# A change to a kernel

A Trainium2 kernel in raw Bass. Each change is traced through the code before it is run; then its result is given, and at the end why.

## The inputs

From the reference program:

~~~python
D_MODEL = 1024
BATCH = 1
SEQ = 512
DEPTH = 1
DEC_BATCH = 1
DEC_SEQ = 2048
PAST_LEN = 128
MIX_WIDTH = D_MODEL
FOURIER_WIDTH = D_MODEL // 2
N_FOURIER_GROUPS = 4
FOURIER_GROUP = FOURIER_WIDTH // N_FOURIER_GROUPS
HEAD_DIM = 64
N_HEADS = (MIX_WIDTH - FOURIER_WIDTH) // HEAD_DIM
N_KV_HEADS = 2
Q_PER_KV = N_HEADS // N_KV_HEADS
ATTN_WIDTH = N_HEADS * HEAD_DIM
KV_WIDTH = N_KV_HEADS * HEAD_DIM
IN_WIDTH = FOURIER_WIDTH + ATTN_WIDTH + 2 * KV_WIDTH
WINDOW = 128
BLOCK = 128
D_FF = 4 * D_MODEL
LN_EPS = 1e-5
DEEPNORM_ALPHA = (2.0 * DEPTH) ** 0.25
DEEPNORM_BETA = (8.0 * DEPTH) ** -0.25
NEG_BIG = -1e30
kernel_name = 'hymba_fnet_swa_alibi_deepnorm_encoder'
_drawn_inputs = setup_inputs
def setup_inputs(seed: int = 0) -> dict:
    key = jax.random.key(seed)
    ks = jax.random.split(key, 16)
    f32 = jnp.float32
    nrm = lambda k, shape, s: jax.random.normal(k, shape, f32) * s
    return {
        'x_prompt': nrm(ks[0], (BATCH, SEQ, D_MODEL), 1.0),
        'x_sample': nrm(ks[1], (DEC_BATCH, DEC_SEQ, D_MODEL), 1.0),
        'ln_emb_g': 1.0 + nrm(ks[2], (D_MODEL,), 0.02),
        'ln_emb_b': nrm(ks[3], (D_MODEL,), 0.02),
        'w_in': nrm(ks[4], (DEPTH, D_MODEL, IN_WIDTH), D_MODEL ** -0.5),
        'w_fourier': nrm(ks[5], (DEPTH, N_FOURIER_GROUPS, FOURIER_GROUP, FOURIER_GROUP), FOURIER_GROUP ** -0.5),
        'sink_logits': nrm(ks[6], (DEPTH, N_HEADS), 0.5),
        'w_out': nrm(ks[7], (DEPTH, MIX_WIDTH, D_MODEL), DEEPNORM_BETA * MIX_WIDTH ** -0.5),
        'ln_mix_g': 1.0 + nrm(ks[8], (DEPTH, D_MODEL), 0.02),
        'ln_mix_b': nrm(ks[9], (DEPTH, D_MODEL), 0.02),
        'w_ff1': nrm(ks[10], (DEPTH, D_MODEL, D_FF), D_MODEL ** -0.5),
        'w_ff2': nrm(ks[11], (DEPTH, D_FF, D_MODEL), DEEPNORM_BETA * D_FF ** -0.5),
        'ln_ffn_g': 1.0 + nrm(ks[12], (DEPTH, D_MODEL), 0.02),
        'ln_ffn_b': nrm(ks[13], (DEPTH, D_MODEL), 0.02),
    }
def setup_inputs(seed=0):
    import zlib
    import numpy as np
    out = dict(_drawn_inputs(seed))
    spreads = {}
    factors = {'ln_emb_b': 2.796,
     'sink_logits': 8.0,
     'ln_mix_g': 7.653,
     'ln_mix_b': 7.287,
     'ln_ffn_g': 8.284,
     'ln_ffn_b': 7.924}
    for name, (base, spread) in spreads.items():
        noise = np.random.default_rng([zlib.crc32(name.encode()), seed]).standard_normal(out[name].shape)
        drawn = base * np.exp(spread * noise) if base else spread * noise
        out[name] = __import__('jax').numpy.asarray(drawn.astype(out[name].dtype))
    for name, factor in factors.items():
        out[name] = (out[name] * factor).astype(out[name].dtype)
    return out
~~~

## The kernel

This version passes the check below. Parts that the changes do not touch are left out, as marked.

~~~python
import itertools
import math
from contextlib import ExitStack
import numpy as np
import concourse.bass as bass
from concourse import mybir
F32 = mybir.dt.float32
F32R = mybir.dt.float32r
ACT = mybir.ActivationFunctionType
ALU = mybir.AluOpType
P = 128
D = 1024
KT = D // P
# ... lines 14 to 18 left out
NT = TOK // P
# ... lines 20 to 38 left out
X_FIRST = 4
# ... lines 40 to 43 left out
UP_ORDER = (("P1", "A11", "B11"), ("P6", "S2", "T2"), ("P2", "A12", "B21"), ("P5", "S1", "T1"), ("P7", "S3", "T3"),
            ("P4", "A22", "T4"), ("P3", "S4", "B22"))
DOWN_ORDER = (("P1", "A11", "B11"), ("P6", "S2", "T2"), ("P2", "A12", "B21"), ("P7", "S3", "T3"), ("P5", "S1", "T1"),
# ... lines 47 to 49 left out
X_SLOT = {b: j for j, (_, _, b) in enumerate(UP_ORDER)}
# ... lines 51 to 55 left out
def split_mm(tensor, out, w_hi, w_lo, m_hi, m_lo, first, last, again=False):
    tensor.matmul(out, w_lo, m_hi, start=first, stop=False, skip_group_check=again)
    tensor.matmul(out, w_hi, m_lo, start=False, stop=False, skip_group_check=again)
    return tensor.matmul(out, w_hi, m_hi, start=False, stop=last, skip_group_check=again)
def keep_busy(tensor, out, a, b, n):
    for _ in range(n):
        tensor.matmul(out, a, b, start=True, stop=True)
class Phase:
    def __init__(self, nc, ctx, phase, held):
        self.nc, self.ctx, self.phase, self.held, self.used = nc, ctx, phase, held, []
# ... lines 66 to 70 left out
    def sb(self, name, shape, dt=F32):
        return self.ctx.enter_context(self.nc.sbuf_tensor(f"{self.phase}_{name}", shape, dt))
    def ps(self, name, shape):
        return self.ctx.enter_context(self.nc.psum_tensor(f"{self.phase}_{name}", shape, F32))
    def sem(self, name):
        self.used.append(self.nc.alloc_semaphore(f"{self.phase}_{name}"))
        return self.used[-1]
    def sems(self, name, n):
        return [self.sem(f"{name}{i}") for i in range(n)]
# ... lines 80 to 84 left out
        al = Phase(nc, ctx, "a", held)
        x_nrm = place[:, 0:TPG * D].rearrange("p (j c) -> p j c", j=TPG)
        xg_own, gain, shift = (place[:, (TPG + i) * D:(TPG + i + 1) * D] for i in range(3))
        w_raw = place[:, (TPG + 3) * D:]
        w_hi = al.sb("w_hi", [P, KT, IN_W], F32R)
        w_lo = al.sb("w_lo", [P, KT, IN_W], F32R)
# ... lines 91 to 97 left out
        mv = al.sb("mv", [P, TPG, 2])
        var_eps = al.sb("var_eps", [P, TPG])
        rstd = al.sb("rstd", [P, TPG])
        mhalf = al.sb("mhalf", [P, TPG])
        eps = al.sb("eps", [P, TPG])
        bank = al.ps("bank", [P, 8, 512])
# ... lines 104 to 110 left out
        x_first_ld = al.sems("x_first_ld", TPG)
        x_ld, x_free = al.sems("x_ld", TPG), al.sem("x_free")
        stats_done, var_done, rstd_done = al.sem("stats_done"), al.sem("var_done"), al.sem("rstd_done")
        ACT_TILES = (2, 3)
        sums_of = al.sb("sums", [P, 4])
# ... lines 116 to 484 left out
    first, middle = (u[:, :, at] if len(u.shape) == 3 else u[:, at:at + 1] for at in (0, size // 2))
# ... lines 486 to 489 left out
def fold_short(dve, u_short, half_fold, ends, bias):
# ... lines 491 to 498 left out
    to = u_short.rearrange("p i t -> p (i t)")[:, 0:1024].rearrange("p (k i s) -> p k i s", k=2, i=4)
    for kind in range(2):
        for tiles, op in parts:
            op = op if kind == 0 else {ALU.add: ALU.subtract, ALU.subtract: ALU.add}[op]
            last = dve.tensor_tensor(to[:, kind, tiles, :], halves[:, 0, tiles, :], halves[:, 1, tiles, :], op)
# ... lines 504 to 506 left out
    low, high = u
# ... lines 508 to 513 left out
def fourier(nc, held, proj_d, mixing, ident, u_short, sine_folds, short_table, tables, raw_tables, t_ld, folding, heads_d, stage_st,
            out_st, load_keys_values, load_queries):
    SHORT, LONG = (size for _, size in SEQS)
# ... lines 517 to 532 left out
    with ExitStack() as ctx:
        al = Phase(nc, ctx, "b", held)
# ... lines 535 to 544 left out
        mix = al.sb("mix", [P, NFG, 2, P])
        heads_more = [al.sb(f"heads{i}", [P, LONG]) for i in range(2)]
        bank = al.ps("bank", [P, 8, 512])
        u_cos0, u_flat = u_short, u_short.rearrange("p i t -> p (i t)")
        place = [u_flat, None, u_b[:], u_left[:, LONG:], u_left[:, 0:LONG], u_flat, u_a[:]]
# ... lines 550 to 555 left out
        mix_made, mix_done = al.sem("mix_made"), al.sem("mix_done")
# ... lines 557 to 574 left out
        def _(sp):
# ... lines 576 to 583 left out
            def load_left(cols, at, loaded):
                for g in range(NFG):
                    slot = 0 if g < 2 else 32
# ... lines 587 to 622 left out
        def _(dve):
# ... lines 624 to 637 left out
            def table_low(i):
                hi, lo = tables[2 + i]
# ... lines 640 to 804 left out
        def _(pe):
            def turn(n):
# ... lines 807 to 815 left out
            def sums(n, part):
# ... lines 817 to 820 left out
                hi, lo = z_hi[:, n % 2, part, :], z_lo[:, n % 2, part, :]
                def product(b, at, w, row0, table, col, first, last):
                    t_hi, t_lo = table
                    return split_mm(pe, bank[:, b, at:at + w], hi[:, row0:row0 + P], lo[:, row0:row0 + P],
                                    t_hi[:, col:col + w], t_lo[:, col:col + w], first, last)
# ... lines 826 to 893 left out
def attend(nc, held, bias_d, ident, operands, load_queries, heads_d, fourier_st, ot_st, load_w_out, load_first_heads):
# ... lines 895 to 901 left out
    with ExitStack() as ctx:
        al = Phase(nc, ctx, "c", held)
        k_raw, vt_raw, q_raw, snk, k_ld, v_ld, q_ld, snk_in = operands
# ... lines 905 to 1116 left out
        def _(pe):
            def scores(b, s, h, kbs):
# ... lines 1119 to 1126 left out
                out, keys = sc[:, h % 2, 0:w], bass.ds((b + (kbs[0] - 1)) * P, w)
# ... lines 1128 to 1130 left out
            def turn(b, s, h, kbs):
# ... lines 1132 to 1148 left out
            def outputs(b, s):
                wait(pe, ot_done, b)
                pe.wait_ge(o_nrm_done, b + 1)
                flat = o_nrm[:, s, :, :].rearrange("p h d -> p (h d)")
# ... lines 1153 to 1183 left out
def shape_constants():
    out = {"ident": np.eye(P, dtype=np.float32)}
    turn = 2 * np.pi * (np.outer(np.arange(P), np.arange(P)) % P) / P
# ... lines 1187 to 1212 left out
    return {k: v.astype(np.float32) for k, v in out.items()}
def mix_rows(n):
    g, q, half = pair_of(n // 2)[0], pair_of(n // 2)[1], n % 2
# ... lines 1216 to 1233 stand in the diff
        stats = al.sb("stats", [P, 2, 2, 6])
        mv = al.sb("mv", [P, 2, 2])
        var_eps = al.sb("var_eps", [P, 2])
        rstd = al.sb("rstd", [P, 2])
        mix = al.ps("mix", [P, 2, 2, 512])
        turn = al.ps("turn", [P, 2, 2, 512])
        const_in, const_set = al.sem("const_in"), al.sem("const_set")
        w_hi_done, w_split = al.sem("w_hi_done"), al.sem("w_split")
# ... lines 1242 to 1248 stand in the diff
        block = al.block()
        @block.sync
        def _(sp):
            sp.dma_start(gain, ln_g.partition_broadcast(P)).then_inc(const_in, 16)
            sp.dma_start(shift, ln_b.partition_broadcast(P)).then_inc(const_in, 16)
# ... lines 1254 to 1270 stand in the diff
                pool.wait_ge(h_split, n - 1)
                pool.dma_start(h_raw[:, n % 2, :, :], heads_v[:, :, mix_rows(n)]).then_inc(h_ld[n % 2], 16)
            def load_x(n):
                pool.wait_ge(y_done, n - 1)
                pool.dma_start(xn[:, n % 2, :], xn_d[mix_rows(n), :]).then_inc(xn_ld[n % 2], 16)
# ... lines 1276 to 1298 left out
        def _(act):
# ... lines 1300 to 1304 left out
            def take_quarters(n):
# ... lines 1306 to 1312 left out
                else:
                    if q:
                        act.wait_ge(mixed_done, q)
                    act.copy(b12, turn[:, s, 0, :])
                    act.copy(mixed[:, q % 2, X_SLOT["B22"], :], turn[:, s, 1, :]).then_inc(quarters_done, 1)
            split_heads(0)
            for half in range(2):
                cols = slice(half * 512, (half + 1) * 512)
                for k in range(KT):
# ... lines 1322 to 1333 stand in the diff
                s = n % 2
                dve.wait_ge(h_hi_done, n + 1)
                dve.tensor_tensor(h_lo[:, s, :, :], h_raw[:, s, :, :], h_hi[:, s, :, :].bitcast(F32),
                                  ALU.subtract).then_inc(h_split, 1)
            def norm(n):
                s = n % 2
                dve.wait_ge(mix_done, n + 1)
# ... lines 1341 to 1344 left out
                for h in range(2):
                    cols = slice(h * 512, (h + 1) * 512)
                    add = dve.scalar_tensor_tensor(y[:, s, cols], xn[:, s, cols], ALPHA, mix[:, s, h, :],
                                                   ALU.mult, ALU.add)
                add.then_inc(y_done, 1)
                dve.drain()
                for h in range(2):
                    dve.bn_stats(stats[:, s, h, :], y[:, s, h * 512:(h + 1) * 512])
                dve.drain()
                dve.bn_aggr(mv[:, s, :], stats[:, s, :, :]).then_inc(stats_done, 1)
# ... lines 1355 to 1368 stand in the diff
                dve.wait_ge(quarters_done, 2 * q + 2)
                dve.tensor_tensor(m[:, X_SLOT["T1"], :], b12, m[:, X_SLOT["B11"], :], ALU.subtract)
                dve.tensor_tensor(m[:, X_SLOT["T3"], :], m[:, X_SLOT["B22"], :], b12, ALU.subtract)
                dve.drain()
                dve.tensor_tensor(m[:, X_SLOT["T2"], :], m[:, X_SLOT["B22"], :], m[:, X_SLOT["T1"], :], ALU.subtract)
# ... lines 1374 to 1379 stand in the diff
                for k in range(KT):
                    dve.wait_ge(w_hi_done, half * KT + k + 1)
                    dve.tensor_tensor(w_lo[:, k, cols], w_raw[k][:, cols], w_hi[:, k, cols].bitcast(F32),
                                      ALU.subtract).then_inc(w_split, 1)
            rest_of_heads(1)
            for n in range(NT):
# ... lines 1386 to 1395 stand in the diff
                s = n % 2
                for h in range(2):
                    cols = slice(h * 512, (h + 1) * 512)
                    for k in range(KT):
                        if h == 0 and k == 0:
                            pe.wait_ge(h_split, n + 1)
                            if n >= 2:
                                pe.wait_ge(y_done, n - 1)
                        if n == 0:
                            pe.wait_ge(w_split, h * KT + k + 1)
                        mm = split_mm(pe, mix[:, s, h, :], h_hi[:, s, k, :], h_lo[:, s, k, :],
                                      w_hi[:, k, cols], w_lo[:, k, cols], k == 0, k == KT - 1)
                mm.then_inc(mix_done, 1)
            def transpose(n):
                s = n % 2
                pe.wait_ge(x1_done, n + 1)
                if n >= 2:
                    pe.wait_ge(quarters_done, n - 1)
                for k in range(KT):
                    mm = pe.transpose(turn[:, s, k // 4, (k % 4) * P:(k % 4 + 1) * P],
                                      x1[:, s, k * P:(k + 1) * P], ident[:])
                mm.then_inc(turned, 1)
            pe.wait_ge(w_ld[0], 16)
# ... lines 1419 to 1451 stand in the diff
        c_done = {c: al.sem(f"c{c}_done") for c in (12, 21, 22)}
        c_read = {c: al.sem(f"c{c}_read") for c in (11, 12, 21, 22)}
        h_done = {c: al.sem(f"h{c}_done") for c in (11, 12, 21, 22)}
# ... lines 1455 to 1458 left out
        def pairs(eng, body):
            for g in range(len(UP_GROUPS)):
# ... lines 1461 to 1465 left out
                for p in range(NP - 4, NP - 1):
                    body(g, p, p % 2, False, False)
                body(g, NP - 1, 1, False, True)
        def x_slot(g, j, high):
            at, size = X_AT[g][j], 4 * UP_GROUPS[g][1]
            if high:
                flat = x_hi[:, at:at + size]
            elif at < X_FIRST * 1536:
                flat = x_first[:, at:at + size]
            else:
                flat = x_rest[:, at - X_FIRST * 1536:at - X_FIRST * 1536 + size]
            return flat.rearrange("p (q k c) -> p q k c", k=4, c=P)
        def near_end(g, p):
            return NP - p if isinstance(p, int) and g < LAST else 0
        @block.sync
        def _(sp):
# ... lines 1482 to 1489 left out
            def load_w_sums(p):
                sp.dma_start(w_sum[:], ws_d[bass.ds(p * P, P), :].rearrange("p (b c) -> p b c", b=4)
                             ).then_inc(w_sum_ld, 16)
# ... lines 1493 to 1504 left out
            def body(g, p, s, start, end):
# ... lines 1506 to 1526 left out
                elif g:
                    store_sums(g - 1, n - 1, NP - 1)
                for c in (11, 22, 21):
# ... lines 1530 to 1543 stand in the diff
                        pool.wait_ge(prod_done, (g * NP - 5) * NPROD if freed is None else (g * NP - 1) * NPROD + freed + 1)
                    pool.dma_start(x_slot(g, j, False).rearrange("p q k c -> p q (k c)"),
                                   xb_d[q:first_pair(g + 1), :, j, :].rearrange("q p c -> p q c")).then_inc(x_ld[j], 16)
        @block.vector
        def _(dve):
            def x_low(g, j):
                lo = x_slot(g, j, False)
                dve.wait_ge(x_hi_done, g * NPROD + j + 1)
                dve.tensor_tensor(lo.bitcast(F32R), lo, x_slot(g, j, True).bitcast(F32), ALU.subtract
                                  ).then_inc(x_split, 1)
            def w_sums(n, s, first):
# ... lines 1555 to 1562 left out
                dve.tensor_tensor(w_sum[:, 1, :], w_sum[:, 0, :], raw[:, 0, :], ALU.subtract)
                dve.drain()
                dve.tensor_tensor(w_sum[:, 3, :], raw[:, 1, :], w_sum[:, 1, :], ALU.subtract).then_inc(w_summed, 1)
            def wa_low_raw(n, s):
                dve.wait_ge(wa_hi_done, 2 * n + 1)
                return dve.tensor_tensor(wa_lo[:, s, 0:2, :], w_raw[s][:, 0:2, :], wa_hi[:, s, 0:2, :].bitcast(F32),
                                         ALU.subtract)
            def wa_low_sum(n, s):
                dve.wait_ge(wa_hi_done, 2 * n + 2)
                dve.tensor_tensor(wa_lo[:, s, 2:4, :], w_sum[:, 0:2, :], wa_hi[:, s, 2:4, :].bitcast(F32),
                                  ALU.subtract).then_inc(wa_split, 1)
            def wb_low(n, s):
                dve.wait_ge(wb_hi_done, n + 1)
                dve.tensor_tensor(wb_lo[:, 1:3, :], w_sum[:, 2:4, :], wb_hi[:, 1:3, :].bitcast(F32), ALU.subtract)
                dve.tensor_tensor(wb_lo[:, 0, :], w_raw[s][:, 2, :], wb_hi[:, 0, :].bitcast(F32), ALU.subtract
                                  ).then_inc(wb_split, 1)
            def h_sums(n, w):
                for c in h_done:
                    dve.wait_ge(h_done[c], n + 1)
                dve.wait_ge(h_sum_st, 16 * n + 16)
                dve.tensor_tensor(h_sum[:, 0, 0:w], h[:, 0, 1, 0:w], h[:, 1, 1, 0:w], ALU.add)
# ... lines 1584 to 1589 left out
            def body(g, p, s, start, end):
# ... lines 1591 to 1593 left out
                if near + 1 in X_EARLY[g]:
                    x_low(g + 1, X_EARLY[g][near + 1])
                if start and g == 0:
                    x_low(g, 2)
                    x_low(g, 3)
                elif start:
                    x_low(g, 5 - g)
                wb_low(n, s)
                dve.wait_ge(prod_done, n * NPROD + 2)
                dve.wait_ge(p1_done, n + 1)
                dve.wait_ge(c_read[12], n + 1)
                dve.tensor_tensor(u2[:, 0:w], bank[:, s, BANK["P6"], 0:w], p1[:, 0:w], ALU.add).then_inc(u2_done, 1)
                if start:
                    if g != 1:
                        x_low(g, 4)
# ... lines 1609 to 1629 left out
                dve.wait_ge(prod_done, n * NPROD + 6)
                dve.tensor_tensor(u3[:, 0:w], bank[:, s, BANK["P4"], 0:w], u3[:, 0:w], ALU.add
                                  ).then_inc(c_done[21], 1)
                if near == 1:
                    x_low(g + 1, 3 - g)
# ... lines 1635 to 1647 stand in the diff
            def x_high(g, j):
                act.wait_ge(x_ld[j], 16 * (g + 1))
                act.copy(x_slot(g, j, True), x_slot(g, j, False)).then_inc(x_hi_done, 1)
            def wa_high_raw(n, s):
                act.wait_ge(w_ld[s], (n - s) * 8 + 16)
                act.copy(wa_hi[:, s, 0:2, :], w_raw[s][:, 0:2, :]).then_inc(wa_hi_done, 1)
            def wa_high_sum(g, n, s):
                if g:
                    act.wait_ge(w_sum_ld, (n - NP) * 16 + 48)
                elif isinstance(n, int) and n < 2:
                    act.wait_ge(w_sum_ld, n * 16 + 16)
                else:
                    act.wait_ge(w_summed, n - 1)
                act.copy(wa_hi[:, s, 2:4, :], w_sum[:, 0:2, :]).then_inc(wa_hi_done, 1)
            def wa_high(g, n, s):
                wa_high_raw(n, s)
                wa_high_sum(g, n, s)
            def wb_high(n, s):
                act.copy(wb_hi[:, 1:3, :], w_sum[:, 2:4, :])
                act.copy(wb_hi[:, 0, :], w_raw[s][:, 2, :]).then_inc(wb_hi_done, 1)
            def relu(n, c, src, w):
                if c != 12:
                    act.wait_ge(h_st[c], 16 * n + 16)
                act.wait_ge(h_summed, n + 1)
                act.activation(h[:, c // 10 - 1, c % 10 - 1, 0:w], src, ACT.Relu).then_inc(c_read[c], 1)
            def square(n, c, w):
                dst = h[:, c // 10 - 1, c % 10 - 1, 0:w]
                act.wait_ge(c_read[c], n + 2)
# ... lines 1676 to 1680 left out
            def body(g, p, s, start, end):
                n, w = g * NP + p, UP_GROUPS[g][1]
                more = not (end and g == LAST)
                near = near_end(g, p)
# ... lines 1685 to 1690 stand in the diff
                    if g:
                        finish(n - 1, 12, u2[:, 0:UP_GROUPS[g - 1][1]], UP_GROUPS[g - 1][1])
                    if g != 1:
                        x_high(g, 4)
# ... lines 1695 to 1705 left out
                if near == 1:
                    x_high(g + 1, 4 - g)
                finish(n, 21, u3[:, 0:w], w)
                if more:
                    act.wait_ge(prod_done, n * NPROD + NPROD)
# ... lines 1711 to 1746 stand in the diff
                    elif prod == "P7":
                        pe.wait_ge(u2_done, n + 1)
                        pe.wait_ge(wb_split, n + 1)
                    elif prod == "P4":
# ... lines 1751 to 1753 left out
                    pe.wait_ge(x_split, g * NPROD + j + 1)
                    first = prod in ("P1", "P6", "P5", "P4")
                    out = bank[:, s, BANK[prod], 0:w].rearrange("p (q c) -> p q c", c=P)
                    side, i = W_SLOT[a]
                    for k in range(4):
                        cols = slice(k * P, (k + 1) * P)
                        hi, lo = (wb_hi[:, i, cols], wb_lo[:, i, cols]) if side else (wa_hi[:, s, i, cols],
                                                                                     wa_lo[:, s, i, cols])
# ... lines 1762 to 1769 stand in the diff
    raw = {"B11": 0, "B21": 2, "B22": 3}
    g, j, k = step
    size, col = UP_GROUPS[g][1], first_pair(g) * P
    _, a, b = DOWN_ORDER[j]
    sp.dma_start(slot[:, 512 - size:512], h_d[H_ORDER.index(a), k * P:(k + 1) * P, col:col + size]).then_inc(loaded, 16)
    src, at = (w2_d, raw[b]) if b in raw else (t_d, T_ORDER.index(b))
    sp.dma_start(slot[:, 512:1024], src[k * P:(k + 1) * P, at * 512:at * 512 + 512]).then_inc(loaded, 16)
def mlp_down(nc, held, x1_d, h_d, w2_d, t_d, ln_g, ln_b, out_d, raw_first, op_ld, last_pair):
    NK = FF // (2 * P)
    NPROD = len(DOWN_ORDER)
    NQ = max(half for _, half in UP_GROUPS) // P
    R = 8
# ... lines 1782 to 1789 left out
    with ExitStack() as ctx:
        al = Phase(nc, ctx, "e", held)
        gain = al.sb("gain", [P, D])
        shift = al.sb("shift", [P, D])
        raw_rest = al.sb("raw", [P, R - len(raw_first), 1024])
        raw = [*raw_first, *(raw_rest[:, s, :] for s in range(R - len(raw_first)))]
        hi = al.sb("hi", [P, R, 1024], F32R)
        lo = al.sb("lo", [P, R, 1024], F32R)
        acc = al.sb("acc", [P, 2, NQ, D])
        p1 = al.sb("p1", [P, NQ * 512])
        u2 = al.sb("u2", [P, NQ, 512])
        u3 = al.sb("u3", [P, NQ, 512])
# ... lines 1802 to 1804 left out
        mv = al.sb("mv", [P, 2 * NQ, 2])
        var_eps = al.sb("var_eps", [P, 2 * NQ])
        rstd = al.sb("rstd", [P, 2 * NQ])
        sums = al.sb("sums", [P, 2 * NQ])
        bank = al.ps("bank", [P, 2, 4, 512])
        const_in, const_set = al.sem("const_in"), al.sem("const_set")
        h, h_sum, h_st, h_sum_st = last_pair
        h_summed = al.sem("h_summed")
        hi_done, split, step_done = al.sem("hi_done"), al.sem("split"), al.sem("step_done")
        read = {name: al.sem(f"{name}_read") for name in ("P1", "P6", "P2", "P7", "P5", "P4", "P3")}
# ... lines 1815 to 1818 left out
        y_half, y_done = al.sem("y_half"), al.sem("y_done")
# ... lines 1820 to 1898 left out
        def _(act):
            def high(n):
# ... lines 1901 to 1928 left out
        def _(dve):
# ... lines 1930 to 1943 left out
            def evict(g, j, t):
                prod = DOWN_ORDER[j][0]
# ... lines 1946 to 1962 left out
            def residual(g, j, t):
                prod = DOWN_ORDER[j][0]
# ... lines 1965 to 2027 left out
        def _(pe):
# ... lines 2029 to 2031 left out
            def product(n, t):
                g, j, k = steps[n]
                prod = DOWN_ORDER[j][0]
                s = n % R
                tok = 512 - UP_GROUPS[g][1] + t * P
                if k == 0:
                    name, back = FREED[prod]
                    if g + back >= 0:
                        pe.wait_ge(read[name], first_pair(g + back) + min(t + 1, tiles(g + back)))
                return split_mm(pe, bank[:, (SET[prod] + g) % 2, t, :], hi[:, s, tok:tok + P], lo[:, s, tok:tok + P],
                                hi[:, s, 512:1024], lo[:, s, 512:1024], k == 0 and prod not in AGAIN, k == NK - 1,
                                prod in AGAIN)
# ... lines 2044 to 2056 left out
def build(nc, d, s, y):
    held = []
    with ExitStack() as ctx:
        ident = ctx.enter_context(nc.sbuf_tensor("ac_ident", [P, P], F32))
        snk = ctx.enter_context(nc.sbuf_tensor("c_snk", [P, NH], F32))
        ctx.enter_context(nc.sbuf_tensor("pad", [P, 24], F32))
        vt_raw = ctx.enter_context(nc.sbuf_tensor("c_vt_raw", [P, TOK], F32))
        wf = vt_raw[:, 0:NFG * P].rearrange("p (g d) -> p g d", d=P)
        chan = vt_raw[:, NFG * P:3 * NFG * P].rearrange("p (g i r) -> p g i r", i=2, r=P)
        q_raw = ctx.enter_context(nc.sbuf_tensor("c_q_raw", [P, 2, NH, P], F32))
        k_raw = ctx.enter_context(nc.sbuf_tensor("c_k_raw", [P, NKV, TOK], F32))
# ... lines 2068 to 2074 left out
        in_ld, snk_in, v_ld = (nc.alloc_semaphore(name) for name in ("b_in_ld", "c_snk_in", "c_v_ld"))
        k_ld = [nc.alloc_semaphore(f"c_k_ld{g}") for g in range(NG)]
# ... lines 2077 to 2119 left out
        with ExitStack() as stages:
            q_ld = [nc.alloc_semaphore(f"c_q_ld{slot}") for slot in range(2)]
# ... lines 2122 to 2131 left out
            def load_queries(pool, b, slot=None):
                slot = b if slot is None else slot
# ... lines 2134 to 2139 left out
            x_first = stages.enter_context(nc.sbuf_tensor("u_x_first", [P, X_FIRST * 1536], F32))
            keys = k_raw[:].rearrange("p v t -> p (v t)")
            w_raw = [tile.rearrange("p (b c) -> p b c", b=4) for tile in (
                vt_raw[:, 0:4 * 512], q_raw[:].rearrange("p s h t -> p (s h t)"))]
            small = (vt_raw[:, 4 * 512:5 * 512], keys[:, 8 * 512:9 * 512], keys[:, 9 * 512:10 * 512],
                     keys[:, 4 * 512:8 * 512].rearrange("p (f k c) -> p f k c", f=2, k=2),
# ... lines 2146 to 2151 stand in the diff
            def load_w_first(sp):
                for p in range(2):
                    sp.dma_start(w_raw[p], d["w_ff1"][p * P:(p + 1) * P, :].rearrange("p (b c) -> p b c", b=4)
                                 ).then_inc(w_ld[p], 16)
            def load_x_first(pool):
                for j in range(X_FIRST):
                    pool.dma_start(x_first[:, j * 1536:(j + 1) * 1536].rearrange("p (q c) -> p q c", q=3),
# ... lines 2159 to 2166 stand in the diff
                    for n in range(2):
                        pool.dma_start(h_raw[:, n, :, :], s["heads"].rearrange("(k p) t -> p k t", p=P)[:, :, mix_rows(n)]
                                       ).then_inc(h_ld[n], 16)
                        pool.dma_start(xn[:, n, :], s["x_norm"][mix_rows(n), :]).then_inc(xn_ld[n], 16)
                def load_w_out(sp):
                    for k in range(KT):
                        sp.dma_start(place[:, k * D:(k + 1) * D], d["w_out"][k * P:(k + 1) * P, :]
                                     ).then_inc(w_out_ld[k], 16)
# ... lines 2175 to 2181 stand in the diff
            raw_first = [tile.rearrange("p b c -> p (b c)")[:, half * D:(half + 1) * D] for tile in w_raw for half in range(2)]
# ... lines 2183 to 2190 stand in the diff
           w_ff1, w_ff2, ln_ffn_g, ln_ffn_b):
    import concourse.bacc as bacc
    from concourse.bass_utils import run_bass_kernel_spmd
# ... lines 2194 to 2215 left out
~~~

## The check

Each version is built for the chip and then run in the instruction-level simulator with its race detector on. The run must end, and the outputs must be finite and agree with the reference within bounds. A version can fail by a data race, a semaphore race, a deadlock, NaN or inf, wrong values, a read of memory that it has not written, or a refusal by the build. The simulator fills memory that was never written with NaN and refuses most reads of bytes that still belong to an earlier tile. The race detector takes semaphore waits and drains, with what follows from them, as order. Queue order serves between TensorE's matmuls and transposes, except in the row-tile case below; on another engine it does not order a compute instruction's write after an earlier compute instruction's read, whatever the distance. It also counts as data races, when nothing orders them, two engines on one PSUM bank and 32-partition quadrant, reads included; two matmuls from different row tiles of one tiling mode into one bank and quadrant; and two Pool instructions in which different Q7 cores both read or both write the same 16 partitions, the cores being counted from each operand's start partition. A wait on an engine's compute instruction covers its earlier compute instructions. Most reads of SBUF or PSUM bytes last written under another tensor's name are refused, padding included.

## Change 1, to the kernel above

~~~diff
--- before.py
+++ after.py
@@ -1216,18 +1216,25 @@
     tok0 = UP_GROUPS[g][0] + half * UP_GROUPS[g][1] + q * P
     return slice(tok0, tok0 + P)
 def mix_out(nc, held, xn_d, heads_d, ln_g, ln_b, ident, place, place2, w_ld, x1_d, xb_d, first_tiles, ot_st, mixed_st,
-            load_x_first, load_w_first):
+            load_x_first, load_w_first, ws_d, up_first, x1_st):
     with ExitStack() as ctx:
         al = Phase(nc, ctx, "d", held)
         gain, shift, b12 = place2[:, 0:D], place2[:, D:2 * D], place2[:, 2 * D:2 * D + 4 * P]
-        yg = place2[:, 2 * D + 4 * P:4 * D + 4 * P].rearrange("p (s c) -> p s c", s=2)
-        w_hi = al.sb("w_hi", [P, KT, D], F32R)
-        w_lo = al.sb("w_lo", [P, KT, D], F32R)
-        h_raw, xn, h_ld, xn_ld = first_tiles
-        h_hi = al.sb("h_hi", [P, 2, KT, P], F32R)
-        h_lo = al.sb("h_lo", [P, 2, KT, P], F32R)
+        heads_x, h_raw, xn, h_ld, xn_ld = first_tiles
+        heads_and_w = al.sb("heads_w", [P, 4 * KT * P + KT * D], F32R)
+        h_split_view = heads_and_w[:, 0:4 * KT * P].rearrange("p (s i k c) -> p s i k c", s=2, i=2, k=KT)
+        h_hi, h_lo = h_split_view[:, :, 0, :, :], h_split_view[:, :, 1, :, :]
+        w_hi = heads_and_w[:, 4 * KT * P:].rearrange("p (k c) -> p k c", k=KT)
+        w_lo_flat = al.sb("w_lo", [P, KT * D], F32R)
+        w_lo = w_lo_flat[:].rearrange("p (k c) -> p k c", k=KT)
+        x_first, w_raw_first, x_ld, w1_ld, w_sum_ld = up_first
+        x_hi_first = [heads_and_w[:, j * 1536:(j + 1) * 1536] for j in range(3)]
+        w_sum = heads_x[:, 1536:3584]
+        wa_hi_second, wa_hi_sum = w_lo_flat[:, 4096:4608], w_lo_flat[:, 4608:5632]
         y = al.sb("y", [P, 2, D])
         x1 = al.sb("x1", [P, 2, D])
+        wa_first = al.sb("wa_first", [P, 2, 512], F32R)
+        wa_first_hi, wa_first_lo = wa_first[:, 0, :], wa_first[:, 1, :]
         mixed = place[:, KT * D - 2 * 7 * 4 * P:].rearrange("p (s j c) -> p s j c", s=2, j=7)
         eps = al.sb("eps", [P, 1])
         mhalf = al.sb("mhalf", [P, 1])
@@ -1242,7 +1249,9 @@
         h_hi_done, h_split = al.sem("h_hi_done"), al.sem("h_split")
         mix_done, y_done = al.sem("mix_done"), al.sem("y_done")
         stats_done, var_done, rstd_done = al.sem("stats_done"), al.sem("var_done"), al.sem("rstd_done")
-        x1_done, x1_st = al.sem("x1_done"), al.sems("x1_st", 2)
+        x1_done = al.sem("x1_done")
+        x_first_hi, wa_first_done, x_first_split, wa_first_split = (al.sem(name) for name in (
+            "x_first_hi", "wa_first_done", "x_first_split", "wa_first_split"))
         turned, quarters_done, mixed_done = al.sem("turned"), al.sem("quarters_done"), al.sem("mixed_done")
         heads_v = heads_d.rearrange("(k p) t -> p k t", p=P)
         w_raw = [place[:, k * D:(k + 1) * D] for k in range(KT)]
@@ -1254,17 +1263,18 @@
             for n in range(NT):
                 sp.wait_ge(x1_done, n + 1)
                 sp.dma_start(x1_d[mix_rows(n), :], x1[:, n % 2, :]).then_inc(x1_st[n % 2], 16)
-                if n % 2 and n > 2:
+                if n % 2 and 2 < n < NT - 1:
                     q = n // 2 - 1
                     sp.wait_ge(mixed_done, q + 1)
                     sp.dma_start(xb_d[q], mixed[:, q % 2, :, :]).then_inc(mixed_st[q % 2], 16)
                 if n == 13:
                     load_w_first(sp)
-            sp.wait_ge(mixed_done, NT // 2)
-            sp.dma_start(xb_d[NT // 2 - 1], mixed[:, (NT // 2 - 1) % 2, :, :]).then_inc(mixed_st[(NT // 2 - 1) % 2], 16)
-            for s in range(2):
-                sp.wait_ge(x1_st[s], 16 * (NT // 2))
-            sp.wait_ge(mixed_st[0], 16 * (NT // 4))
+                if n == NT - 2:
+                    sp.wait_ge(mixed_done, NT // 2 - 1)
+                    sp.dma_start(xb_d[NT // 2 - 2], mixed[:, 0, :, :]).then_inc(mixed_st[0], 16)
+                    sp.wait_ge(y_done, NT)
+                    sp.dma_start(w_sum, ws_d[0:P, :]).then_inc(w_sum_ld, 16)
+            sp.wait_ge(x1_st[0], 16 * (NT // 2))
         @block.gpsimd
         def _(pool):
             def load_heads(n):
@@ -1322,12 +1332,25 @@
                     act.wait_ge(w_ld[k], 16)
                     act.copy(w_hi[:, k, cols], w_raw[k][:, cols]).then_inc(w_hi_done, 1)
             split_heads(1)
+            def x_high_first(j):
+                act.wait_ge(x_ld[j], 16)
+                act.copy(x_hi_first[j], x_first[:, j * 1536:(j + 1) * 1536]).then_inc(x_first_hi, 1)
             for n in range(2, NT):
                 split_heads(n)
                 if n > 2:
                     take_quarters(n - 3)
-            for n in range(NT - 3, NT):
+            act.wait_ge(w1_ld, 16)
+            act.copy(wa_first_hi, w_raw_first[:, 0:512]).then_inc(wa_first_done, 1)
+            act.wait_ge(mix_done, NT - 1)
+            x_high_first(0)
+            for n in range(NT - 3, NT - 1):
                 take_quarters(n)
+            act.wait_ge(mix_done, NT)
+            x_high_first(1)
+            act.copy(wa_hi_second, w_raw_first[:, 512:2 * 512])
+            x_high_first(2)
+            act.wait_ge(w_sum_ld, 16)
+            act.copy(wa_hi_sum, w_sum[:, 0:2 * 512])
         @block.vector
         def _(dve):
             def rest_of_heads(n):
@@ -1355,14 +1378,14 @@
                 dve.drain()
                 if n == 0:
                     dve.wait_ge(const_in, 32)
-                dve.scalar_tensor_tensor(yg[:, s, :], y[:, s, :], mv[:, s, 0:1], gain, ALU.subtract,
+                dve.scalar_tensor_tensor(y[:, s, :], y[:, s, :], mv[:, s, 0:1], gain, ALU.subtract,
                                          ALU.mult)
                 dve.drain()
                 dve.wait_ge(rstd_done, n + 1)
                 if n >= 2:
                     dve.wait_ge(turned, n - 1)
                     dve.wait_ge(x1_st[s], 16 * (n // 2))
-                dve.scalar_tensor_tensor(x1[:, s, :], yg[:, s, :], rstd[:, s:s + 1], shift, ALU.mult,
+                dve.scalar_tensor_tensor(x1[:, s, :], y[:, s, :], rstd[:, s:s + 1], shift, ALU.mult,
                                          ALU.add).then_inc(x1_done, 1)
             def mix_quarters(q):
                 m = mixed[:, q % 2, :, :]
@@ -1374,6 +1397,11 @@
                 dve.drain()
                 dve.tensor_tensor(m[:, X_SLOT["T4"], :], m[:, X_SLOT["B21"], :], m[:, X_SLOT["T2"], :], ALU.subtract
                                   ).then_inc(mixed_done, 1)
+            def x_low_first(j):
+                lo = x_first[:, j * 1536:(j + 1) * 1536]
+                dve.wait_ge(x_first_hi, j + 1)
+                dve.tensor_tensor(lo.bitcast(F32R), lo, x_hi_first[j].bitcast(F32), ALU.subtract
+                                  ).then_inc(x_first_split, 1)
             rest_of_heads(0)
             for half in range(2):
                 cols = slice(half * 512, (half + 1) * 512)
@@ -1386,10 +1414,15 @@
                 norm(n)
                 if n + 2 < NT:
                     rest_of_heads(n + 2)
-                if n % 2 == 0 and n >= 4:
-                    mix_quarters(n // 2 - 2)
-            mix_quarters(NT // 2 - 2)
-            mix_quarters(NT // 2 - 1)
+                if n % 2 and 2 < n < NT - 1:
+                    mix_quarters(n // 2 - 1)
+                if n == NT - 2:
+                    mix_quarters(NT // 2 - 2)
+                    x_low_first(0)
+                    dve.wait_ge(wa_first_done, 1)
+                    dve.tensor_tensor(wa_first_lo, w_raw_first[:, 0:512], wa_first_hi.bitcast(F32), ALU.subtract
+                                      ).then_inc(wa_first_split, 1)
+            x_low_first(1)
         @block.tensor
         def _(pe):
             def product(n):
@@ -1419,33 +1452,48 @@
             keep_busy(pe, turn[:, 0, 0, :], w_raw[0][:, 0:P], w_raw[0][:, 0:512], 2)
             product(0)
             product(1)
-            for n in range(2, NT):
+            for n in range(2, NT - 1):
                 product(n)
                 transpose(n - 2)
+            transpose(NT - 3)
+            product(NT - 1)
             transpose(NT - 2)
+            pe.wait_ge(y_done, NT - 1)
+            pe.wait_ge(x_first_split, 1)
+            pe.wait_ge(wa_first_split, 1)
+            x_hi, x_lo = (flat.rearrange("p (q k c) -> p q k c", k=4, c=P) for flat in (
+                x_hi_first[0], x_first[:, 0:1536].bitcast(F32R)))
+            first_out = mix[:, 0, 0, 0:3 * P].rearrange("p (q c) -> p q c", c=P)
+            for k in range(4):
+                cols = slice(k * P, (k + 1) * P)
+                split_mm(pe, first_out, wa_first_hi[:, cols], wa_first_lo[:, cols], x_hi[:, :, k, :], x_lo[:, :, k, :],
+                         k == 0, k == 3)
+            keep_busy(pe, mix[:, 0, 1, 0:3 * P], wa_first_hi[:, 0:P], x_hi[:, :, 0, :], 10)
             transpose(NT - 1)
-def mlp_up(nc, held, xb_d, w1_d, ws_d, h_d, first, xb_st, h_st, h_sum_st, load_down):
+def mlp_up(nc, held, xb_d, w1_d, ws_d, h_d, first, h_st, h_sum_st, load_down):
     NP = FF // (2 * P)
     NPROD = len(UP_ORDER)
     W_SLOT = {"A11": (0, 0), "A12": (0, 1), "S1": (0, 2), "S2": (0, 3), "A22": (1, 0), "S3": (1, 1), "S4": (1, 2)}
     BANK = {"P1": 0, "P2": 0, "P6": 1, "P7": 1, "P5": 2, "P3": 2, "P4": 3}
     with ExitStack() as ctx:
         al = Phase(nc, ctx, "u", held)
-        x_first, w_raw, x_first_ld, w_ld, (p1, u3, c22, h, h_sum) = first
+        x_first, w_raw, x_first_ld, w_ld, (p1, u3, c22, h, h_sum), w_sum_ld, mix_st, x1_st, late = first
         x_rest = al.sb("x_rest", [P, X_ARENA - X_FIRST * 1536])
+        w_sum = al.sb("w_sum", [P, 4, 512])
+        u2 = al.sb("u2", [P, 512])
         x_hi = al.sb("x_hi", [P, X_ARENA], F32R)
-        w_sum = al.sb("w_sum", [P, 4, 512])
         wa_hi = al.sb("wa_hi", [P, 2, 4, 512], F32R)
         wa_lo = al.sb("wa_lo", [P, 2, 4, 512], F32R)
         wb_hi = al.sb("wb_hi", [P, 3, 512], F32R)
         wb_lo = al.sb("wb_lo", [P, 3, 512], F32R)
-        u2 = al.sb("u2", [P, 512])
         bank = al.ps("bank", [P, 2, 4, 512])
         x_ld = [*x_first_ld, *al.sems("x_ld", NPROD - X_FIRST)]
         x_hi_done, x_split = al.sem("x_hi_done"), al.sem("x_split")
         w_summed = al.sem("w_summed")
-        w_sum_st, w_sum_ld = al.sem("w_sum_st"), al.sem("w_sum_ld")
-        wa_hi_done, wa_first, wa_split = al.sem("wa_hi_done"), al.sem("wa_first"), al.sem("wa_split")
+        w_sum_st = al.sem("w_sum_st")
+        wa_hi_done, wa_split = al.sem("wa_hi_done"), al.sem("wa_split")
+        wa_second = al.sem("wa_second")
+        late_quarters, late_mixed = al.sem("late_quarters"), al.sem("late_mixed")
         wb_hi_done, wb_split = al.sem("wb_hi_done"), al.sem("wb_split")
         prod_done, p1_done = al.sem("prod_done"), al.sem("p1_done")
         u2_done, u3_done = al.sem("u2_done"), al.sem("u3_done")
@@ -1530,14 +1578,16 @@
                     store_h(g, n, c, p)
                     if c == 11 and g == 0 and not start and not end:
                         store_w_sums(n + 1, p + 1)
-            load_w_sums(0)
+                if g == 0 and isinstance(p, int) and p == 1:
+                    sp.wait_ge(late_mixed, 1)
+                    sp.dma_start(xb_d[NT // 2 - 1], late).then_inc(mix_st[1], 16)
             pairs(sp, body)
         @block.gpsimd
         def _(pool):
             for g in range(len(UP_GROUPS)):
                 q = first_pair(g)
-                if g == 1:
-                    pool.wait_ge(xb_st, 16 * (NT // 4))
+                if g < 2:
+                    pool.wait_ge(mix_st[g], 16 * (NT // 4))
                 for j in range(0 if g else X_FIRST, NPROD):
                     if g:
                         freed = X_FREED[g][j]
@@ -1635,13 +1685,25 @@
                 dve.wait_ge(prod_done, n * NPROD + 7)
                 dve.tensor_tensor(u2[:, 0:w], bank[:, s, BANK["P3"], 0:w], u2[:, 0:w], ALU.add
                                   ).then_inc(c_done[12], 1)
+                if g == 0 and isinstance(p, int) and p == 1:
+                    late_mix()
+            def late_mix():
+                t1, t2, t3, t4 = (late[:, X_SLOT[name], :] for name in ("T1", "T2", "T3", "T4"))
+                dve.wait_ge(late_quarters, 1)
+                dve.tensor_tensor(t3, late[:, X_SLOT["B22"], :], t1, ALU.subtract)
+                dve.drain()
+                dve.tensor_tensor(t1, t1, late[:, X_SLOT["B11"], :], ALU.subtract)
+                dve.drain()
+                dve.tensor_tensor(t2, late[:, X_SLOT["B22"], :], t1, ALU.subtract)
+                dve.drain()
+                dve.tensor_tensor(t4, late[:, X_SLOT["B21"], :], t2, ALU.subtract).then_inc(late_mixed, 1)
             dve.sem_inc(u3_done, 2)
             dve.sem_inc(c_done[12], 2)
             dve.sem_inc(c_done[21], 2)
-            wa_low_raw(0, 0).then_inc(wa_first, 1)
-            x_low(0, 0)
-            x_low(0, 1)
+            dve.sem_inc(x_split, 2)
             wa_low_sum(0, 0)
+            dve.tensor_tensor(wa_lo[:, 0, 1, :], w_raw[0][:, 1, :], wa_hi[:, 0, 1, :].bitcast(F32), ALU.subtract
+                              ).then_inc(wa_second, 1)
             pairs(dve, body)
         @block.scalar
         def _(act):
@@ -1685,6 +1747,9 @@
                 act.wait_ge(prod_done, n * NPROD + 1)
                 act.wait_ge(u3_done, n + 2)
                 act.copy(p1[:, 0:w], bank[:, s, BANK["P1"], 0:w]).then_inc(p1_done, 1)
+                if start and g == 0:
+                    act.copy(late[:, X_SLOT["T1"], :], bank[:, 1, 2, :])
+                    act.copy(late[:, X_SLOT["B22"], :], bank[:, 1, 3, :]).then_inc(late_quarters, 1)
                 if near in X_EARLY[g]:
                     x_high(g + 1, X_EARLY[g][near])
                 if start:
@@ -1711,36 +1776,39 @@
                     wb_high(n + 1, 1 - s)
                 if near != 1:
                     finish(n, 12, u2[:, 0:w], w)
-            wa_high_raw(0, 0)
-            x_high(0, 0)
+            act.sem_inc(wa_hi_done, 2)
+            act.sem_inc(x_hi_done, 3)
             for c in c_read:
                 act.sem_inc(c_read[c], 1)
                 if c != 12:
                     act.sem_inc(h_st[c], 16)
             act.sem_inc(h_summed, 1)
             act.sem_inc(h_sum_st, 16)
-            x_high(0, 1)
-            wa_high_sum(0, 0, 0)
-            x_high(0, 2)
+            x_high(0, 3)
+            act.wait_ge(x1_st[1], 16 * (NT // 2))
             wb_high(0, 0)
-            x_high(0, 3)
             pairs(act, body)
         @block.tensor
         def _(pe):
             def body(g, p, s, start, end):
                 n, w = g * NP + p, UP_GROUPS[g][1]
                 for j, (prod, a, b) in enumerate(UP_ORDER):
+                    if start and g == 0 and prod == "P1":
+                        pe.sem_inc(prod_done, 1)
+                        continue
                     if prod == "P1":
-                        if start and g == 0:
-                            pe.wait_ge(wa_first, 1)
-                        else:
-                            pe.wait_ge(wa_split, n + 1)
+                        if g == 0 and isinstance(p, int) and p == 1:
+                            pe.wait_ge(late_quarters, 1)
+                        pe.wait_ge(wa_split, n + 1)
                         pe.wait_ge(c_read[11], n + 1)
                     elif prod == "P6":
                         if start and g == 0:
                             pe.wait_ge(wa_split, 1)
+                            pe.wait_ge(c_read[11], 1)
                         pe.wait_ge(u3_done, n + 1)
                     elif prod == "P2":
+                        if start and g == 0:
+                            pe.wait_ge(wa_second, 1)
                         pe.wait_ge(p1_done, n + 1)
                     elif prod == "P5":
                         pe.wait_ge(c_done[12], n + 1)
@@ -1762,8 +1830,6 @@
                         mm = split_mm(pe, out, hi, lo, x_slot(g, j, True)[:, :, k, :],
                                       x_slot(g, j, False)[:, :, k, :].bitcast(F32R), first and k == 0, k == 3, not first)
                     mm.then_inc(prod_done, 1)
-            pe.wait_ge(w_ld[1], 16)
-            keep_busy(pe, bank[:, 1, 3, :], w_raw[1][:, 0, 0:P], w_raw[1][:, 0, :], 3)
             pairs(pe, body)
             keep_busy(pe, bank[:, 0, 0, 0:384], wa_hi[:, 0, 0, 0:P], x_slot(LAST, 0, True)[:, 0:3, 0, :], 10)
 def load_step(sp, step, slot, loaded, h_d, w2_d, t_d):
@@ -2146,6 +2212,8 @@
                      keys[:, 0:4 * 512].rearrange("p (b c) -> p b c", b=4))
             x_ld = [nc.alloc_semaphore(f"u_x_first_ld{j}") for j in range(X_FIRST)]
             w_ld = [nc.alloc_semaphore(f"u_w_ld{slot}") for slot in range(2)]
+            w_sum_ld = nc.alloc_semaphore("u_w_sum_ld")
+            x1_st = [nc.alloc_semaphore(f"d_x1_st{slot}") for slot in range(2)]
             w_out_ld = [nc.alloc_semaphore(f"d_w_ld{k}") for k in range(KT)]
             ot_st = [nc.alloc_semaphore(f"c_ot_st{slot}") for slot in range(2)]
             mixed_st = [nc.alloc_semaphore(f"d_mixed_st{slot}") for slot in range(2)]
@@ -2159,8 +2227,9 @@
                                    s["xb"][0:3, :, j, :].rearrange("q p c -> p q c")).then_inc(x_ld[j], 16)
             with ExitStack() as mixing:
                 place = mixing.enter_context(nc.sbuf_tensor("d_place", [P, KT * D], F32))
-                h_raw = mixing.enter_context(nc.sbuf_tensor("d_h_raw", [P, 2, KT, P], F32))
-                xn = mixing.enter_context(nc.sbuf_tensor("d_xn", [P, 2, D], F32))
+                heads_x = mixing.enter_context(nc.sbuf_tensor("d_heads_x", [P, 2 * KT * P + 2 * D], F32))
+                h_raw = heads_x[:, 0:2 * KT * P].rearrange("p (s k c) -> p s k c", s=2, k=KT)
+                xn = heads_x[:, 2 * KT * P:].rearrange("p (s c) -> p s c", s=2)
                 h_ld = [nc.alloc_semaphore(f"d_h_ld{slot}") for slot in range(2)]
                 xn_ld = [nc.alloc_semaphore(f"d_xn_ld{slot}") for slot in range(2)]
                 def load_first_heads(pool):
@@ -2175,7 +2244,8 @@
                 attend(nc, held, d["bias"], ident, (k_raw, vt_raw, q_raw, snk, k_ld, v_ld, q_ld, snk_in), load_queries,
                        s["heads"], out_st[4], ot_st, load_w_out, load_first_heads)
                 mix_out(nc, held, s["x_norm"], s["heads"], d["ln_mix_g"], d["ln_mix_b"], ident, place, keys, w_out_ld,
-                        s["x1"], s["xb"], (h_raw, xn, h_ld, xn_ld), ot_st, mixed_st, load_x_first, load_w_first)
+                        s["x1"], s["xb"], (heads_x, h_raw, xn, h_ld, xn_ld), ot_st, mixed_st, load_x_first, load_w_first,
+                        s["ws"], (x_first, vt_raw[:, 0:4 * 512], x_ld, w_ld[0], w_sum_ld), x1_st)
             h_st = {c: nc.alloc_semaphore(f"u_h{c}_st") for c in (11, 21, 22)}
             h_sum_st = nc.alloc_semaphore("u_h_sum_st")
             op_ld = [nc.alloc_semaphore(f"e_op_ld{slot}") for slot in range(8)]
@@ -2183,8 +2253,9 @@
             def load_down(sp, slot):
                 for n in (2 * slot, 2 * slot + 1):
                     load_step(sp, (0, 0, n), raw_first[n], op_ld[n], s["h"], d["w_ff2"], s["t"])
-            mlp_up(nc, held, s["xb"], d["w_ff1"], s["ws"], s["h"], (x_first, w_raw, x_ld, w_ld, small), mixed_st[1], h_st, h_sum_st,
-                   load_down)
+            mlp_up(nc, held, s["xb"], d["w_ff1"], s["ws"], s["h"], (x_first, w_raw, x_ld, w_ld, small, w_sum_ld, mixed_st, x1_st,
+                    place[:, KT * D - 7 * 4 * P:].rearrange("p (j c) -> p j c", j=7)),
+                   h_st, h_sum_st, load_down)
         mlp_down(nc, held, s["x1"], s["h"], d["w_ff2"], s["t"], d["ln_ffn_g"], d["ln_ffn_b"], y, raw_first, op_ld,
                  (*small[3:], h_st, h_sum_st))
 def kernel(x_prompt, x_sample, ln_emb_g, ln_emb_b, w_in, w_fourier, sink_logits, w_out, ln_mix_g, ln_mix_b,
~~~

### Trace

1. The diff, hunk by hunk.
 - `mix_out` signature and buffers: h_hi, h_lo and w_hi become views of `d_heads_w`; w_lo becomes a view of `d_w_lo`. `x_hi_first`, `w_sum` (heads_x 1536:3584) and `wa_hi_second`/`wa_hi_sum` (w_lo_flat 4096:5632) are named inside them. `wa_first` is new and yg goes.
 - Semaphores: `x1_st` comes from outside; four new ones appear.
 - sync: the last xb store moves to `mlp_up`, and the w_sum load moves here.
 - scalar: early high parts of x 0..2 and of the first weights.
 - vector: yg becomes y; new mix_quarters schedule; `x_low_first`.
 - tensor: product(NT-1) is reordered, and the first P1 is computed into mix[:,0,0].
 - `mlp_up` allocations: w_sum and u2 move before x_hi.
 - `mlp_up` queues: the late xb store, gpsimd waits, `late_mix`, semaphore preloads, late quarter copies, skip of P1 at n=0, keep_busy removed.
 - `build`: new semaphores, `d_heads_x`, new arguments, `late` view of place.

2. Constants: TOK = 512 + 2048 = 2560, so NT = 20, KT = 8 and D = 1024. heads_x has 2*8*128 + 2*1024 = 4096 words. heads_w has 4096 + 8192 = 12288 words. w_lo has 8192.

3. Does x_high_first(0) overwrite operands in use? It writes heads_w 0:1536, which is h_hi slot 0 (0:1024) and half of h_lo slot 0 (1024:2048). It follows `act.wait_ge(mix_done, NT - 1)`, so product(18), the last slot 0 product, is complete. product(19) reads slot 1, at 2048:4096. Part 1 (1536:3072) and part 2 (3072:4608, into w_hi) follow `act.wait_ge(mix_done, NT)`. `wa_hi_second` and `wa_hi_sum` in w_lo follow the same wait. All closed.

4. Does the w_sum load overwrite h_raw or xn? It covers 1536:3584, which is the end of h_raw slot 1 (1024:2048), xn slot 0 (2048:3072) and half of slot 1. It follows `sp.wait_ge(y_done, NT)`. y_done 20 comes after norm(19)'s read of xn and after mix_done 20, which followed h_split and h_hi_done. Closed.

5. Is there a cycle at the end of the mix phase? DVE at n=18 runs mix_quarters(8), waiting for quarters_done 18. That needs take_quarters(17), which needs transpose(17). PE issues transpose(17) before product(19), on x1_done 18. ACT reaches take_quarters(17) after w1_ld (the load is issued at n == 13) and mix_done 19, both independent of DVE's wait. x_low_first(0) needs x_first_hi 1, which ACT gives before that. product(19) needs h_split 20, given by rest_of_heads(19) at n=17, and y_done 18. DVE then runs norm(19), giving y_done 20 for sync. Sync had waited for mixed_done 9, which came from DVE at n=18. ACT's last wait, on w_sum_ld, follows. No cycle appears in the printed lines; the engine of the variance steps stands in omitted lines.

6. mix_quarters at odd n: n=3 gives q=0 and waits for quarters_done 2. ACT reaches take_quarters(0) at its n=3, after split_heads(3), whose h data DVE does not withhold at that point. transpose(0) is issued after product(2). n=17 gives q=7 and needs quarters_done 16. take_quarters(15) is at ACT n=18, after split_heads(18), which does not wait for DVE past n=17. transpose(15) is issued after product(17). Closed as far as the lines show.

7. yg becoming y: the first operation writes y in place elementwise, after `dve.drain()` behind bn_aggr. The second reads it after another drain. y is next written by norm(n+2), after DVE drains. Closed.

8. The early P1: PE waits for y_done 19, so the DVE read of mix[:,0] is past. DVE's norm(19) reads mix[:,1], which is another pair of banks. wa_first_split 1 and x_first_split 1 cover both low parts. The output has 384 columns in one bank, with start only at k == 0. keep_busy uses mix[:,0,1], which was read before y_done 19. Closed.

9. Late quarters: `late` is place 4608:8192, which is mixed slot 1, for q = 9. x_rest at g=0 takes slots j = 4..6. If these are packed as slots 0..3 are, they cover x_rest 0:4608 and end where `late` starts. The g=1 loads wait for `mix_st[1]` at 80, which includes the late store. In `late_mix`, T3 = B22 - b12 is formed before T1 = b12 - B11, with a drain between, then T2, then T4. The values agree with mix_quarters.

10. What does `mlp_up` now read without writing? The high parts: `act.sem_inc(x_hi_done, 3)` replaces x_high(0, 0..2), and `act.sem_inc(wa_hi_done, 2)` replaces wa_high_raw and wa_high_sum for n=0. The load of w_sum, `load_w_sums(0)`, is removed. Which writes stand in for them?
 - P6 at n=0 reads `x_slot(g, j, True)`, which is `x_hi[:, at:at + size]` of tensor `u_x_hi`.
 - `wa_low_sum(0, 0)` reads `w_sum[:, 0:2, :]` of `u_w_sum` and `wa_hi[:, s, 2:4, :]` of `u_wa_hi`.
 - The writers are ACT into `d_heads_w` and `d_w_lo`, and the DMA into `d_heads_x`.

11. Do the addresses coincide? From the start of place, heads_x is at 8192:12288, heads_w at 12288:24576 and w_lo from 24576. If `u_x_rest` has 9728 words, `u_w_sum` starts at 9728, which is heads_x 1536, and u2 ends at 12288. Then x_hi starts exactly at heads_w. With X_ARENA = 9728 + 6144 = 15872, x_hi ends at 28160. wa_hi[:,0,1] is then at 28672, which is w_lo 4096, and wa_hi[:,0,2:4] is at w_lo 4608. X_ARENA is in left-out lines, but the numbers fit: the change means `mlp_up` to find data by address.

12. Is that a legal read here? `x_hi`, `wa_hi` and `w_sum` are separate `al.sb` allocations of phase "u". Their names differ from `d_heads_w`, `d_w_lo` and `d_heads_x`. The check refuses most reads of bytes last written under another tensor's name. The buffers handled by passing a view (`late`, `x_first`, `small`, `w_raw`) keep their names; these three do not. If the addresses did not coincide instead, the bytes would belong to yet another tensor or be unwritten. Either way the read is bad.

13. Does some "u" write come between? DVE's first data instruction is `wa_low_sum(0, 0)`. Its wait, `wa_hi_done` 2, is met by the bare sem_inc. No DMA into u_w_sum precedes it, because the prologue's `load_w_sums(0)` is gone, and no copy into wa_hi[:,0,2:4] precedes. ACT's `wb_high(0, 0)` also reads `w_sum[:, 2:4, :]` under the u name. Nothing printed closes the suspicion. Lines 66 to 70 of `Phase` are left out, but `sb` as printed always enters a new `sbuf_tensor`.

14. PSUM shows the same pattern. `act.copy(p1[:, 0:w], bank[:, s, BANK["P1"], 0:w])` at n=0 reads `u_bank` where the result was written as `d_mix`. The late copies read `bank[:, 1, 2, :]`, written as `d_turn`.

15. Weighing: the synchronisation inside the mix phase holds in the printed lines. The first fault met is in `mlp_up`'s prologue, on every schedule: `wa_low_sum(0, 0)` or `wb_high(0, 0)` reads u_w_sum and u_wa_hi bytes last written under d names. A race at the phase border is only possible. The forecast is a refused read of another tensor's bytes.

Verdict before the run: it reads memory that it has not written, or goes out of bounds (chance of passing: 10 in 100).

### Result

The version read memory that it had not written, or went out of bounds.

~~~text
RuntimeError: Attempt to read data for sbuf tensor u_w_sum (id: 70) accessed memory that's potentially conflicting with
  - d_heads_x (line 2230, 
~~~

## Why change 1 failed

Another version passed the same check. Against the failing version (the hunks that bear on the fault; one other is left out):

~~~diff
--- before.py
+++ after.py
@@ -1242,8 +1242,7 @@
         mv = al.sb("mv", [P, 2, 2])
         var_eps = al.sb("var_eps", [P, 2])
         rstd = al.sb("rstd", [P, 2])
-        mix = al.ps("mix", [P, 2, 2, 512])
-        turn = al.ps("turn", [P, 2, 2, 512])
+        mix, turn = (bank[:, i, :, :].rearrange("p (s h) c -> p s h c", s=2) for i in range(2))
         const_in, const_set = al.sem("const_in"), al.sem("const_set")
         w_hi_done, w_split = al.sem("w_hi_done"), al.sem("w_split")
         h_hi_done, h_split = al.sem("h_hi_done"), al.sem("h_split")
@@ -1470,6 +1469,7 @@
                          k == 0, k == 3)
             keep_busy(pe, mix[:, 0, 1, 0:3 * P], wa_first_hi[:, 0:P], x_hi[:, :, 0, :], 10)
             transpose(NT - 1)
+    return x_hi_first, w_sum.rearrange("p (b c) -> p b c", b=4), w_lo_flat[:, 4096:5632].rearrange("p (b c) -> p b c", b=3), mixed[:, 1, :, :]
 def mlp_up(nc, held, xb_d, w1_d, ws_d, h_d, first, h_st, h_sum_st, load_down):
     NP = FF // (2 * P)
     NPROD = len(UP_ORDER)
@@ -1477,7 +1477,7 @@
     BANK = {"P1": 0, "P2": 0, "P6": 1, "P7": 1, "P5": 2, "P3": 2, "P4": 3}
     with ExitStack() as ctx:
         al = Phase(nc, ctx, "u", held)
-        x_first, w_raw, x_first_ld, w_ld, (p1, u3, c22, h, h_sum), w_sum_ld, mix_st, x1_st, late = first
+        x_first, w_raw, x_first_ld, w_ld, (p1, u3, c22, h, h_sum), w_sum_ld, mix_st, x1_st, bank, (x_hi_first, w_sum_first, wa_hi_first, late) = first
         x_rest = al.sb("x_rest", [P, X_ARENA - X_FIRST * 1536])
         w_sum = al.sb("w_sum", [P, 4, 512])
         u2 = al.sb("u2", [P, 512])
@@ -1486,7 +1486,6 @@
         wa_lo = al.sb("wa_lo", [P, 2, 4, 512], F32R)
         wb_hi = al.sb("wb_hi", [P, 3, 512], F32R)
         wb_lo = al.sb("wb_lo", [P, 3, 512], F32R)
-        bank = al.ps("bank", [P, 2, 4, 512])
         x_ld = [*x_first_ld, *al.sems("x_ld", NPROD - X_FIRST)]
         x_hi_done, x_split = al.sem("x_hi_done"), al.sem("x_split")
         w_summed = al.sem("w_summed")
@@ -1516,7 +1515,9 @@
                 body(g, NP - 1, 1, False, True)
         def x_slot(g, j, high):
             at, size = X_AT[g][j], 4 * UP_GROUPS[g][1]
-            if high:
+            if high and g == 0 and j < len(x_hi_first):
+                flat = x_hi_first[j]
+            elif high:
                 flat = x_hi[:, at:at + size]
             elif at < X_FIRST * 1536:
                 flat = x_first[:, at:at + size]
@@ -1617,13 +1618,18 @@
                 dve.wait_ge(wa_hi_done, 2 * n + 1)
                 return dve.tensor_tensor(wa_lo[:, s, 0:2, :], w_raw[s][:, 0:2, :], wa_hi[:, s, 0:2, :].bitcast(F32),
                                          ALU.subtract)
+            def wa_low_first():
+                dve.tensor_tensor(wa_lo[:, 0, 2:4, :], w_sum_first[:, 0:2, :], wa_hi_first[:, 1:3, :].bitcast(F32), ALU.subtract
+                                  ).then_inc(wa_split, 1)
+                dve.tensor_tensor(wa_lo[:, 0, 1, :], w_raw[0][:, 1, :], wa_hi_first[:, 0, :].bitcast(F32), ALU.subtract
+                                  ).then_inc(wa_second, 1)
             def wa_low_sum(n, s):
                 dve.wait_ge(wa_hi_done, 2 * n + 2)
                 dve.tensor_tensor(wa_lo[:, s, 2:4, :], w_sum[:, 0:2, :], wa_hi[:, s, 2:4, :].bitcast(F32),
                                   ALU.subtract).then_inc(wa_split, 1)
-            def wb_low(n, s):
+            def wb_low(n, s, sums=w_sum):
                 dve.wait_ge(wb_hi_done, n + 1)
-                dve.tensor_tensor(wb_lo[:, 1:3, :], w_sum[:, 2:4, :], wb_hi[:, 1:3, :].bitcast(F32), ALU.subtract)
+                dve.tensor_tensor(wb_lo[:, 1:3, :], sums[:, 2:4, :], wb_hi[:, 1:3, :].bitcast(F32), ALU.subtract)
                 dve.tensor_tensor(wb_lo[:, 0, :], w_raw[s][:, 2, :], wb_hi[:, 0, :].bitcast(F32), ALU.subtract
                                   ).then_inc(wb_split, 1)
             def h_sums(n, w):
@@ -1648,7 +1654,7 @@
                     x_low(g, 3)
                 elif start:
                     x_low(g, 5 - g)
-                wb_low(n, s)
+                wb_low(n, s, w_sum_first if start and g == 0 else w_sum)
                 dve.wait_ge(prod_done, n * NPROD + 2)
                 dve.wait_ge(p1_done, n + 1)
                 dve.wait_ge(c_read[12], n + 1)
@@ -1701,9 +1707,7 @@
             dve.sem_inc(c_done[12], 2)
             dve.sem_inc(c_done[21], 2)
             dve.sem_inc(x_split, 2)
-            wa_low_sum(0, 0)
-            dve.tensor_tensor(wa_lo[:, 0, 1, :], w_raw[0][:, 1, :], wa_hi[:, 0, 1, :].bitcast(F32), ALU.subtract
-                              ).then_inc(wa_second, 1)
+            wa_low_first()
             pairs(dve, body)
         @block.scalar
         def _(act):
@@ -1724,8 +1728,8 @@
             def wa_high(g, n, s):
                 wa_high_raw(n, s)
                 wa_high_sum(g, n, s)
-            def wb_high(n, s):
-                act.copy(wb_hi[:, 1:3, :], w_sum[:, 2:4, :])
+            def wb_high(n, s, sums=w_sum):
+                act.copy(wb_hi[:, 1:3, :], sums[:, 2:4, :])
                 act.copy(wb_hi[:, 0, :], w_raw[s][:, 2, :]).then_inc(wb_hi_done, 1)
             def relu(n, c, src, w):
                 if c != 12:
@@ -1786,7 +1790,7 @@
             act.sem_inc(h_sum_st, 16)
             x_high(0, 3)
             act.wait_ge(x1_st[1], 16 * (NT // 2))
-            wb_high(0, 0)
+            wb_high(0, 0, w_sum_first)
             pairs(act, body)
         @block.tensor
         def _(pe):
@@ -1827,6 +1831,8 @@
                         cols = slice(k * P, (k + 1) * P)
                         hi, lo = (wb_hi[:, i, cols], wb_lo[:, i, cols]) if side else (wa_hi[:, s, i, cols],
                                                                                      wa_lo[:, s, i, cols])
+                        if start and g == 0 and not side:
+                            hi = wa_hi_first[:, i - 1, cols]
                         mm = split_mm(pe, out, hi, lo, x_slot(g, j, True)[:, :, k, :],
                                       x_slot(g, j, False)[:, :, k, :].bitcast(F32R), first and k == 0, k == 3, not first)
                     mm.then_inc(prod_done, 1)
@@ -2243,9 +2249,10 @@
                                      ).then_inc(w_out_ld[k], 16)
                 attend(nc, held, d["bias"], ident, (k_raw, vt_raw, q_raw, snk, k_ld, v_ld, q_ld, snk_in), load_queries,
                        s["heads"], out_st[4], ot_st, load_w_out, load_first_heads)
-                mix_out(nc, held, s["x_norm"], s["heads"], d["ln_mix_g"], d["ln_mix_b"], ident, place, keys, w_out_ld,
+                bank = stages.enter_context(nc.psum_tensor("u_bank", [P, 2, 4, 512], F32))
+                of_mix = mix_out(nc, held, s["x_norm"], s["heads"], d["ln_mix_g"], d["ln_mix_b"], ident, place, keys, w_out_ld,
                         s["x1"], s["xb"], (heads_x, h_raw, xn, h_ld, xn_ld), ot_st, mixed_st, load_x_first, load_w_first,
-                        s["ws"], (x_first, vt_raw[:, 0:4 * 512], x_ld, w_ld[0], w_sum_ld), x1_st)
+                        s["ws"], (x_first, vt_raw[:, 0:4 * 512], x_ld, w_ld[0], w_sum_ld), x1_st, bank)
             h_st = {c: nc.alloc_semaphore(f"u_h{c}_st") for c in (11, 21, 22)}
             h_sum_st = nc.alloc_semaphore("u_h_sum_st")
             op_ld = [nc.alloc_semaphore(f"e_op_ld{slot}") for slot in range(8)]
@@ -2253,8 +2260,7 @@
             def load_down(sp, slot):
                 for n in (2 * slot, 2 * slot + 1):
                     load_step(sp, (0, 0, n), raw_first[n], op_ld[n], s["h"], d["w_ff2"], s["t"])
-            mlp_up(nc, held, s["xb"], d["w_ff1"], s["ws"], s["h"], (x_first, w_raw, x_ld, w_ld, small, w_sum_ld, mixed_st, x1_st,
-                    place[:, KT * D - 7 * 4 * P:].rearrange("p (j c) -> p j c", j=7)),
+            mlp_up(nc, held, s["xb"], d["w_ff1"], s["ws"], s["h"], (x_first, w_raw, x_ld, w_ld, small, w_sum_ld, mixed_st, x1_st, bank, of_mix),
                    h_st, h_sum_st, load_down)
         mlp_down(nc, held, s["x1"], s["h"], d["w_ff2"], s["t"], d["ln_ffn_g"], d["ln_ffn_b"], y, raw_first, op_ld,
                  (*small[3:], h_st, h_sum_st))
~~~

The refused read is of `u_w_sum`, whose bytes were last written as `d_heads_x`. In `mix_out`, `w_sum = heads_x[:, 1536:3584]`, and `sp.dma_start(w_sum, ws_d[0:P, :])` fills it under that name. `mlp_up` then allocates its own `w_sum = al.sb("w_sum", [P, 4, 512])`. The change drops `load_w_sums(0)`, so nothing printed writes this tensor before `wa_low_sum(0, 0)` on vector or `wb_high(0, 0)` on scalar reads it. The message does not name the instruction; one of these two is likely.

The rule comes from the check: most reads of SBUF or PSUM bytes last written under another tensor's name are refused. The semaphores do not matter to it.

The repair returns the views from `mix_out` and reads `w_sum_first`, `wa_hi_first` and `x_hi_first[j]` at the first step. It also shares one `u_bank` in PSUM. The reads now go to the tensor that was written: a cure, not a silencing.

A chip knows no tensor names. It would read the right sums if `u_w_sum` begins exactly at word 1536 of `d_heads_x`. The order of the allocations suggests that, but the value of `X_ARENA` is not printed, and the message shows only an overlap. Harm on a chip is therefore not settled and not run.

The trace in hindsight. The forecast was right. Steps 10 and 12 decided it, and step 13 named both candidate readers; the message confirms the pair `u_w_sum` and `d_heads_x`.

Step 6 is false in its first case: "ACT reaches take_quarters(0) at its n=3" does not meet quarters_done 2. That needs take_quarters(1), at ACT's n=4, and transpose(1), issued after product(3). Its closing still holds in the printed lines.

Step 11 rested on a guessed X_ARENA of 15872. Steps 5, 6 and 9 lean on left-out lines. The result settles that the two tensors overlap, not the exact offset. The PSUM fault of step 14 is absent from the passing version, which takes `mix` and `turn` from `bank`. That version's pass also finds no deadlock or race in the reordered mix tail, in the simulator.

To carry over. When a change computes a later phase's first operands early and replaces that phase's loads and copies with bare `sem_inc` calls, check for each first read that it names the tensor that was written; most reads at equal addresses under a new allocation that has not written them are refused by this check, in SBUF as step 12's rule states.
